# A change to a kernel

A Trainium2 kernel in Tile for eight cores. Each change is traced through the code before it is run; then its result is given, and at the end why.

## The reference

~~~python
import math
import jax, jax.numpy as jnp
from jax import lax
import numpy as np
D_MODEL = 1024
BATCH = 1
SEQ = 512
DEPTH = 1
D_MIX = D_MODEL
HGRN_HEADS = 4
HGRN_HEAD_DIM = 128
D_HGRN = HGRN_HEADS * HGRN_HEAD_DIM
HGRN_CHUNK = 64
TMLP_GROUPS = 4
TMLP_GROUP_DIM = 128
D_TMLP = TMLP_GROUPS * TMLP_GROUP_DIM
TMLP_CHUNK = 128
D_IN = 4 * D_HGRN + 2 * D_TMLP
N_EXPERT_GROUPS = 4
EXPERTS_PER_GROUP = 8
N_EXPERTS = N_EXPERT_GROUPS * EXPERTS_PER_GROUP
TOP_K_IN_GROUP = 2
D_EXPERT = 256
RMS_EPS = 1e-6
LN_EPS = 1e-5
F_FLOOR = 1e-30
kernel_name = "hybrid_hgrn2_tokenmlp_hmoe"
def rmsnorm(x, gain):
    x32 = x.astype(jnp.float32)
    y = x32 * lax.rsqrt(jnp.mean(x32 * x32, axis=-1, keepdims=True) + RMS_EPS)
    return y.astype(x.dtype) * gain
def hgrn2_mixer(q_raw, f_raw, i_raw, g_raw, lower_bound, g_norm):
    B, T, _ = q_raw.shape
    H, K, C = HGRN_HEADS, HGRN_HEAD_DIM, HGRN_CHUNK
    nC = T // C
    q = jax.nn.silu(q_raw.astype(jnp.float32))
    lb = lower_bound.astype(jnp.float32)
    f = lb + (1.0 - lb) * jax.nn.sigmoid(f_raw.astype(jnp.float32))
    log_f = jnp.log(jnp.maximum(f, F_FLOOR))
    k = 1.0 - f
    v = i_raw.astype(jnp.float32)
    def to_chunks(a):
        return a.reshape(B, nC, C, H, K).transpose(1, 0, 3, 2, 4)
    mask = jnp.tril(jnp.ones((C, C), dtype=bool))[:, :, None]
    def step(S, inp):
        qc, kc, vc, lfc = inp
        b = jnp.cumsum(lfc, axis=2)
        inter = jnp.einsum('bhtk,bhkv->bhtv', qc * jnp.exp(b), S)
        diff = b[:, :, :, None, :] - b[:, :, None, :, :]
        decay = jnp.where(mask, jnp.exp(jnp.where(mask, diff, 0.0)), 0.0)
        attn = jnp.einsum('bhtk,bhsk,bhtsk->bhts', qc, kc, decay)
        o = inter + jnp.einsum('bhts,bhsv->bhtv', attn, vc)
        b_end = b[:, :, -1, :]
        S = jnp.exp(b_end)[..., None] * S + jnp.einsum(
            'bhsk,bhsv->bhkv', kc * jnp.exp(b_end[:, :, None, :] - b), vc)
        return S, o
    S0 = jnp.zeros((B, H, K, K), jnp.float32)
    _, o = lax.scan(step, S0, (to_chunks(q), to_chunks(k), to_chunks(v), to_chunks(log_f)))
    o = o.transpose(1, 0, 3, 2, 4).reshape(B, T, H, K)
    o = rmsnorm(o, g_norm.astype(jnp.float32))
    g = jax.nn.silu(g_raw.astype(jnp.float32)).reshape(B, T, H, K)
    return (o * g).reshape(B, T, D_HGRN).astype(q_raw.dtype)
def token_mlp_mixer(u_raw, v_raw, ln_g, ln_b, w_s, b_s):
    B, T, _ = u_raw.shape
    G, Cg, P = TMLP_GROUPS, TMLP_GROUP_DIM, TMLP_CHUNK
    nC = T // P
    u = jax.nn.gelu(u_raw, approximate=False).reshape(B, nC, P, G, Cg)
    v = jax.nn.gelu(v_raw, approximate=False).reshape(B, nC, P, G, Cg)
    v32 = v.astype(jnp.float32)
    mu = jnp.mean(v32, axis=-1, keepdims=True)
    var = jnp.mean(jnp.square(v32 - mu), axis=-1, keepdims=True)
    vn = ((v32 - mu) * lax.rsqrt(var + LN_EPS)).astype(v.dtype)
    vn = vn * ln_g.reshape(G, Cg) + ln_b.reshape(G, Cg)
    w = jnp.where(jnp.tril(jnp.ones((P, P), dtype=bool))[None], w_s, 0.0)
    mixed = jnp.einsum('gts,bnsgc->bntgc', w, vn) + b_s.T[None, None, :, :, None]
    return (u * mixed).reshape(B, T, D_TMLP)
def hierarchical_moe(h, w_router_group, w_router_expert, w_gate, w_up, w_down):
    B, T, D = h.shape
    hf = h.reshape(B * T, D)
    p_group = jax.nn.softmax(jnp.einsum('nd,dg->ng', hf, w_router_group).astype(jnp.float32), axis=-1)
    g_idx = jnp.argmax(p_group, axis=-1)
    p_sel = jnp.max(p_group, axis=-1)
    e_logits = jnp.einsum('nd,de->ne', hf, w_router_expert).astype(jnp.float32)
    e_logits = e_logits.reshape(-1, N_EXPERT_GROUPS, EXPERTS_PER_GROUP)
    in_group = jnp.take_along_axis(e_logits, g_idx[:, None, None], axis=1)[:, 0, :]
    top_vals, top_idx = lax.top_k(in_group, TOP_K_IN_GROUP)
    w_top = p_sel[:, None] * jax.nn.softmax(top_vals, axis=-1)
    e_idx = g_idx[:, None] * EXPERTS_PER_GROUP + top_idx
    combine = jnp.sum(jax.nn.one_hot(e_idx, N_EXPERTS, dtype=jnp.float32) * w_top[..., None], axis=1)
    combine = combine.astype(h.dtype).reshape(B, T, N_EXPERTS)
    def per_sequence(args):
        hb, cb = args
        hid = jax.nn.silu(jnp.einsum('td,edf->tef', hb, w_gate)) * jnp.einsum('td,edf->tef', hb, w_up)
        return jnp.einsum('tef,efd->td', hid * cb[..., None], w_down)
    return lax.map(per_sequence, (h, combine))
def setup_float32(seed: int = 0) -> dict:
    key = jax.random.key(0)
    ks = jax.random.split(key, 20)
    f32 = jnp.float32
    nrm = lambda k, shape, scale: jax.random.normal(k, shape, f32) * scale
    gain = lambda k, shape: 1.0 + 0.05 * jax.random.normal(k, shape, f32)
    P = TMLP_CHUNK
    return {
        "x": jax.random.normal(ks[0], (BATCH, SEQ, D_MODEL), f32),
        "lb_logits": nrm(ks[1], (DEPTH, D_HGRN), 0.5),
        "norm_mix": gain(ks[2], (DEPTH, D_MODEL)),
        "w_in": nrm(ks[3], (DEPTH, D_MODEL, D_IN), D_MODEL ** -0.5),
        "hgrn_norm": gain(ks[4], (DEPTH, HGRN_HEAD_DIM)),
        "tmlp_ln_g": gain(ks[5], (DEPTH, D_TMLP)),
        "tmlp_ln_b": nrm(ks[6], (DEPTH, D_TMLP), 0.02),
        "w_spatial": nrm(ks[7], (DEPTH, TMLP_GROUPS, P, P), 0.5 * P ** -0.5),
        "b_spatial": 1.0 + nrm(ks[8], (DEPTH, TMLP_GROUPS, P), 0.05),
        "w_out": nrm(ks[9], (DEPTH, D_MIX, D_MODEL), D_MIX ** -0.5),
        "norm_ffn": gain(ks[10], (DEPTH, D_MODEL)),
        "w_router_group": nrm(ks[11], (DEPTH, D_MODEL, N_EXPERT_GROUPS), D_MODEL ** -0.5),
        "w_router_expert": nrm(ks[12], (DEPTH, D_MODEL, N_EXPERTS), D_MODEL ** -0.5),
        "w_gate": nrm(ks[13], (DEPTH, N_EXPERTS, D_MODEL, D_EXPERT), D_MODEL ** -0.5),
        "w_up": nrm(ks[14], (DEPTH, N_EXPERTS, D_MODEL, D_EXPERT), D_MODEL ** -0.5),
        "w_down": nrm(ks[15], (DEPTH, N_EXPERTS, D_EXPERT, D_MODEL), D_EXPERT ** -0.5),
        "norm_final": gain(ks[16], (D_MODEL,)),
    }
def reference_float32(x, lb_logits, norm_mix, w_in, hgrn_norm, tmlp_ln_g, tmlp_ln_b, w_spatial, b_spatial,
              w_out, norm_ffn, w_router_group, w_router_expert, w_gate, w_up, w_down, norm_final):
    p = jax.nn.softmax(lb_logits.astype(jnp.float32), axis=0)
    lower_bounds = jnp.cumsum(p, axis=0) - p[0:1]
    splits = [D_HGRN, 2 * D_HGRN, 3 * D_HGRN, 4 * D_HGRN, 4 * D_HGRN + D_TMLP]
    for layer in range(DEPTH):
        h = rmsnorm(x, norm_mix[layer])
        z = jnp.einsum('btd,de->bte', h, w_in[layer])
        q_r, f_r, i_r, g_r, u_r, v_r = jnp.split(z, splits, axis=-1)
        y_hgrn = hgrn2_mixer(q_r, f_r, i_r, g_r, lower_bounds[layer], hgrn_norm[layer])
        y_tmlp = token_mlp_mixer(u_r, v_r, tmlp_ln_g[layer], tmlp_ln_b[layer],
                                 w_spatial[layer], b_spatial[layer])
        y = jnp.concatenate([y_hgrn, y_tmlp], axis=-1)
        x = x + jnp.einsum('bte,ed->btd', y, w_out[layer])
        h = rmsnorm(x, norm_ffn[layer])
        x = x + hierarchical_moe(h, w_router_group[layer], w_router_expert[layer],
                                 w_gate[layer], w_up[layer], w_down[layer])
    return rmsnorm(x, norm_final)
_drawn_inputs = setup_float32
def setup_float32(seed=0):
    import zlib
    import numpy as np
    out = dict(_drawn_inputs(seed))
    spreads = {}
    factors = {'tmlp_ln_g': 2.734, 'tmlp_ln_b': 5.56}
    for name, (base, spread) in spreads.items():
        noise = np.random.default_rng([zlib.crc32(name.encode()), seed]).standard_normal(out[name].shape)
        drawn = base * np.exp(spread * noise) if base else spread * noise
        out[name] = __import__('jax').numpy.asarray(drawn.astype(out[name].dtype))
    for name, factor in factors.items():
        out[name] = (out[name] * factor).astype(out[name].dtype)
    return out
def setup_inputs():
    return {k: jnp.asarray(v).astype(jnp.bfloat16) for k, v in setup_float32(0).items()}
def reference(**inputs):
    out = reference_float32(**{k: v.astype(jnp.float32) for k, v in inputs.items()})
    return jax.tree.map(lambda v: v.astype(jnp.bfloat16), out)
~~~

## The kernel

This version passes the check below. Parts that the changes do not touch are left out, as marked.

~~~python
import numpy as np
import ml_dtypes
import concourse.bass as bass
import concourse.tile as tile
from concourse import mybir
BF = mybir.dt.bfloat16
F32 = mybir.dt.float32
ACT = mybir.ActivationFunctionType
ALU = mybir.AluOpType
AX = mybir.AxisListType
GROUPS = [list(range(8))]
STEP = 64
EPS_RMS = 1e-6
EPS_LN = 1e-5
LOGF_FLOOR = -69.07755278982137
def input_shard_spec():
    s8 = ("core_a", "core_b", "hbm")
    return {
        "w_gate": (None, s8, None, None),
        "w_up": (None, s8, None, None),
        "w_down": (None, s8, None, None),
    }
def _consts():
    P = 128
    cols = []
    off = {}
    def add(name, arr):
        off[name] = sum(c.shape[1] for c in cols)
        cols.append(np.asarray(arr, np.float32).reshape(P, -1))
    i = np.arange(P)
    s, t = i[:, None], i[None, :]
    M = np.zeros((P, 8, P))
    for l in range(7):
        m = 1 << l
        mid = (i // (2 * m)) * 2 * m + m
        right = i >= mid
        q = (s >= mid[None, :]) & (s <= t)
        k = (s > t) & (s < mid[None, :])
        M[:, l, :] = np.where(right[None, :], q, k)
    M[:, 7, :] = s <= t
    add("M", M)
# ... lines 42 to 44 left out
    mask = np.zeros((P, 6, 32))
    sl = (i % 32)[:, None]
    tl = np.arange(32)[None, :]
    for l in range(5):
        m = 1 << l
# ... lines 50 to 52 left out
    add("mask", mask)
    add("bm", (i[:, None] // 32 == i[None, :] // 32))
    add("iota", np.broadcast_to(np.repeat(np.arange(1, 65), 4)[None, :], (P, 256)))
    arr = np.concatenate(cols, 1).astype(ml_dtypes.bfloat16)
    idb = np.eye(P).astype(ml_dtypes.bfloat16)
    f32c = np.concatenate([(s % 64 == t % 64) / 1024.0, np.eye(P)], 1).astype(np.float32)
    return arr, off, idb, f32c
def kernel(tc, ins, outs):
# ... lines 61 to 72 left out
    with es:
        W = es.enter_context(tc.tile_pool(name="W", bufs=1))
        S = es.enter_context(tc.tile_pool(name="S", bufs=1))
        PS = es.enter_context(tc.tile_pool(name="PS", bufs=8, space=bass.MemoryType.PSUM))
# ... lines 77 to 86 left out
        def psum(shape, dt=F32):
            return PS.tile(shape, dt, tag="b", name="b")
# ... lines 89 to 91 left out
        xn = W.tile([128, 4, 1024], BF, name="xn")
        idt = W.tile([128, 128], BF, name="idt")
        cb = W.tile([128, carr.shape[1]], BF, name="cb")
        wA = W.tile([128, 6, 8, 128], BF, name="wA")
        gmb = W.tile([128, 8], BF, name="gmb")
        def load_w(idx, col):
            nc.sync.dma_start(
                out=wA[:, idx], in_=win[:, bass.ds(hd * 128 + col, 128)].rearrange("(p k) c -> p k c", k=8)
            )
        D = nc.sync.dma_start
# ... lines 102 to 105 left out
        FF, II, QQ, GG, UU, VV = range(6)
# ... lines 107 to 110 left out
        jt = W.tile([128, 1], F32, name="jt")
        D(out=jt[:], in_=j_dram[bass.ds(jj, 1), :, :].rearrange("o p f -> p (o f)"))
        load_w(GG, 1536)
        wsn = W.tile([128, 128], BF, name="wsn")
        D(out=wsn[:], in_=ins["w_spatial"][0, bass.ds(hd, 1), :, :].rearrange("o t s -> (o t) s"))
        load_w(VV, 2560)
        lng = W.tile([128, 128], BF, name="lng")
        D(out=lng[:], in_=ins["tmlp_ln_g"][0, bass.ds(hd * 128, 128)].partition_broadcast(128))
        lnb = W.tile([128, 128], BF, name="lnb")
        D(out=lnb[:], in_=ins["tmlp_ln_b"][0, bass.ds(hd * 128, 128)].partition_broadcast(128))
        vb2 = W.tile([128, 2], BF, name="vb2")
# ... lines 122 to 124 left out
        wo = W.tile([128, 8, 1024], BF, name="wo")
        wod = ins["w_out"][0].rearrange("(k p) d -> p k d", p=128)
        cf = W.tile([128, 256], F32, name="cf")
        xo = W.tile([128, 512], BF, name="xo")
        wrg = W.tile([128, 4, 2, 4], BF, name="wrg")
        wre = W.tile([128, 4, 2, 32], BF, name="wre")
        gfc = W.tile([128, 2, 2, 2], BF, name="gfc")
        gf = W.tile([128, 512], BF, name="gf")
        gl = W.tile([128, 512], BF, name="gl")
        D(out=wo[:, 4:8], in_=wod[:, 4:8])
        for dh in range(2):
            D(
                out=xo[dh * 64 : dh * 64 + 64, :],
                in_=xf.rearrange("(c t) d -> c t d", t=128)[:, bass.ds(pid * 16, 16), dh * 512 : dh * 512 + 512],
            )
        D(out=wo[:, 0:4], in_=wod[:, 0:4])
        D(out=cf[:], in_=p_dram[:])
        wg = W.tile([128, 4, 8, 256], BF, name="wg")
# ... lines 143 to 145 left out
        D(out=gfc[:], in_=ins["norm_ffn"][0].rearrange("(h q p b) -> p (h q) b", h=2, q=2, b=2))
        for dh in range(2):
            D(
                out=gf[dh * 64 : dh * 64 + 64, :],
                in_=ins["norm_ffn"][0, dh * 512 : dh * 512 + 512].partition_broadcast(64),
            )
        wu = W.tile([128, 4, 8, 256], BF, name="wu")
        wd = W.tile([128, 2, 2, 2, 4, 256], BF, name="wd")
        wd_in = ins["w_down"][0].rearrange("e (k p) (h q f) -> q k h p e f", p=128, h=2, q=2)
        def load_g(e):
            nc.sync.dma_start(out=wg[:, e], in_=ins["w_gate"][0, e].rearrange("(k p) f -> p k f", p=128))
        def load_u(e):
            nc.sync.dma_start(out=wu[:, e], in_=ins["w_up"][0, e].rearrange("(k p) f -> p k f", p=128))
        def load_e(e):
            load_g(e)
            load_u(e)
        def C(name, n=128):
            return cb[:, off[name] : off[name] + n]
# ... lines 164 to 166 left out
        A = W.tile([128, 2, 128], BF, name="A")
        zero = W.tile([128, 256], BF, name="zero")
        nc.vector.memset(zero[:], 0.0)
        epsr = W.tile([128, 1], F32, name="epsr")
        nc.vector.memset(epsr[:], EPS_RMS)
        mhalf = W.tile([128, 4], F32, name="mhalf")
        nc.gpsimd.memset(mhalf[:], -0.5)
        pwarm = S.tile([128, 4], F32, name="pwarm")
        nc.gpsimd.tensor_tensor(pwarm[:], mhalf[:], mhalf[:], ALU.mult)
        nc.gpsimd.tensor_tensor(pwarm[:], pwarm[:], mhalf[:], ALU.pow)
        def rsq(name, dst, src, scale, eps):
            n = src.shape[-1]
            tmp = S.tile([128, n], F32, name=name)
            nc.vector.tensor_scalar(tmp[:], src, scale, eps, ALU.mult, ALU.add)
            return nc.gpsimd.tensor_tensor(dst, tmp[:], mhalf[:, 0:n], ALU.pow)
        def in_order(*insts):
            for first, then in zip(insts, insts[1:]):
                tc.add_manual_dep(
                    then.ins,
                    first.ins.name,
                    mybir.DependencyInfo(mybir.DependencyClass.NoSync, mybir.DependencyReason.DATA),
                    reason="Pool order",
                )
        def rsq_act(name, dst, src, scale):
            n = src.shape[-1]
            tmp = S.tile([128, n], F32, name=name)
            nc.scalar.activation(out=tmp[:], in_=src, func=ACT.Ln, scale=scale, bias=epsr[:])
            nc.scalar.activation(out=dst, in_=tmp[:], func=ACT.Exp, scale=-0.5)
        def warm(n, dep=None):
            pw = psum([128, 256])
            for i in range(n):
                src = zero[:] if dep is None else dep
                nc.tensor.matmul(
                    pw[:, 0 : src.shape[-1]], lhsT=zero[:, 0:128], rhs=src, start=True, stop=True
                )
        warm(18, zero[:, 0:256])
        gmix = W.tile([128, 8], F32, name="gmix")
        nc.vector.tensor_copy(gmix[:], gmb[:])
        ssq = S.tile([128, 4], F32, name="ssq")
        rst = S.tile([128, 4], F32, name="rst")
        nrst = S.tile([128, 4], F32, name="nrst")
        hrst = S.tile([128, 4], F32, name="hrst")
        junk = S.tile([128, 1024], BF, name="junk")
        QE = S.tile([128, 2, 8, 128], BF, name="QE")
        junk2 = QE[:, 0].rearrange("p l t -> p (l t)")
        xT = S.tile([128, 8, 512], BF, name="xT")
        def xpose(c0):
            for k2 in range(4):
# ... lines 215 to 221 left out
                for kk in range(2):
# ... lines 223 to 226 left out
                    else:
                        nc.vector.tensor_scalar(dst, p[:, kk, :], gmix[:, k : k + 1], None, ALU.mult)
        def rowsq(c0):
            nc.scalar.activation(out=junk[:], in_=xn[:, c0, :], func=ACT.Square, accum_out=ssq[:, c0 : c0 + 1])
            nc.vector.tensor_tensor_reduce(
                junk2, xn[:, c0 + 1, :], xn[:, c0 + 1, :], 1.0, 0.0, ALU.mult, ALU.add, ssq[:, c0 + 1 : c0 + 2]
            )
        def proj(dst, c, idx):
            for k in range(8):
                nc.tensor.matmul(
                    dst, lhsT=xT[:, k, c * 128 : c * 128 + 128], rhs=wA[:, idx, k], start=(k == 0), stop=(k == 7)
                )
        def proj2(c0, idx):
            z = psum([128, 2, 128])
            for ci in range(2):
                proj(z[:, ci], c0 + ci, idx)
            return z
# ... lines 244 to 247 left out
        rsq_act("rs", rst[:], ssq[:], 1.0 / 1024)
        nc.vector.tensor_scalar(nrst[:], rst[:], -1.0, None, ALU.mult)
        nc.gpsimd.tensor_scalar(hrst[:], rst[:], 0.5, None, ALU.mult)
        kb = S.tile([128, 4, 128], BF, name="kb")
        lf = S.tile([128, 4, 128], BF, name="lf")
        vb = S.tile([128, 4, 128], BF, name="vb")
        fe = S.tile([128, 4, 128], F32, name="fe")
        fL = S.tile([128, 4, 128], F32, name="fL")
        fs = S.tile([128, 4, 128], F32, name="fs")
        def fexp(c0, zf):
            for ci in range(2):
                nc.scalar.activation(
                    out=fe[:, c0 + ci], in_=zf[:, ci], func=ACT.Exp, scale=nrst[:, c0 + ci : c0 + ci + 1]
                )
        def vpath(c0, zi):
            for ci in range(2):
                c = c0 + ci
                nc.scalar.activation(out=vb[:, c], in_=zi[:, ci], func=ACT.Copy, scale=rst[:, c : c + 1])
        E = S.tile([128, 2, 8, 128], BF, name="E")
        KE = S.tile([128, 2, 7, 128], BF, name="KE")
        qe = S.tile([128, 2, 128], F32, name="qe")
        qL = S.tile([128, 2, 128], F32, name="qL")
        qb = S.tile([128, 2, 128], BF, name="qb")
        kT = S.tile([128, 2, 128], BF, name="kT")
        qT = S.tile([128, 2, 128], BF, name="qT")
        def flog(c0):
            sl = slice(c0, c0 + 2)
            nc.scalar.activation(out=fL[:, sl], in_=fe[:, sl], func=ACT.Ln, bias=1.0)
        def fmin(c0):
            sl = slice(c0, c0 + 2)
            eng = nc.vector if c0 else nc.gpsimd
            eng.tensor_scalar(fe[:, sl], fe[:, sl], float(2.0**60), None, ALU.min)
        def fsig(c0):
            sl = slice(c0, c0 + 2)
            nc.scalar.activation(out=fs[:, sl], in_=fL[:, sl], func=ACT.Exp, scale=-1.0)
        def flf(c0, zf):
            sl = slice(c0, c0 + 2)
            for ci in range(2):
                c = c0 + ci
                nc.vector.scalar_tensor_tensor(lf[:, c], zf[:, ci], nrst[:, c : c + 1], fL[:, c], ALU.mult, ALU.max)
            nc.vector.tensor_scalar(lf[:, sl], lf[:, sl], -LOGF_FLOOR, None, ALU.min)
        def fk(c0):
            sl = slice(c0, c0 + 2)
            eng = nc.vector if c0 else nc.gpsimd
            eng.tensor_scalar(kb[:, sl], fs[:, sl], -1.0, 1.0, ALU.mult, ALU.add)
        def decay(ci, hf):
            pd = psum([128, 4, 128])
            nc.tensor.matmul(
                pd[:],
                lhsT=lf[:, 2 + ci],
                rhs=cb[:, off["M"] + hf * 512 : off["M"] + hf * 512 + 512],
                start=True,
                stop=True,
            )
            nc.scalar.activation(out=E[:, ci, hf * 4 : hf * 4 + 4], in_=pd[:], func=ACT.Exp, scale=-1.0)
        def ke_mul(ci):
            nc.vector.tensor_mul(KE[:, ci], E[:, ci, 0:7], kT[:, ci].unsqueeze(1).broadcast_to([128, 7, 128]))
        def qe_mul(ci):
            nc.vector.tensor_mul(QE[:, ci], E[:, ci], qT[:, ci].unsqueeze(1).broadcast_to([128, 8, 128]))
# ... lines 307 to 316 left out
        for ci in range(2):
            c = 2 + ci
            nc.scalar.activation(out=qe[:, ci], in_=zq[:, ci], func=ACT.Exp, scale=nrst[:, c : c + 1])
        nc.vector.tensor_scalar(qe[:], qe[:], float(2.0**60), None, ALU.min)
        fsig(2)
        decay(0, 0)
# ... lines 323 to 331 left out
        wT = W.tile([128, 128], BF, name="wT")
        nc.vector.tensor_mul(wT[:], pws[:], C("incl"))
        zi_h = proj2(0, II)
        for ci in range(2):
            c = 2 + ci
            nc.vector.scalar_tensor_tensor(
                qb[:, ci], zq[:, ci], rst[:, c : c + 1], qL[:, ci], ALU.mult, ALU.mult
            )
        nc.vector.tensor_copy(kT[:], pkT[:])
# ... lines 341 to 350 left out
        for l0, l1 in ((0, 4), (4, 7)):
            nc.gpsimd.tensor_tensor(
                KE[:, 1, l0:l1],
                E[:, 1, l0:l1],
                kT[:, 1].unsqueeze(1).broadcast_to([128, l1 - l0, 128]),
                ALU.mult,
            )
        ke_mul(0)
# ... lines 359 to 365 left out
        am = S.tile([128, 2, 6, 32], BF, name="am")
        ad = S.tile([128, 2, 32], BF, name="ad")
        Ab = S.tile([128, 2, 4, 32], BF, name="Ab")
# ... lines 369 to 392 left out
        nc.tensor.matmul(pk[:, 1, :], lhsT=C("suf"), rhs=lf[:, 1], start=True, stop=True)
        nc.tensor.matmul(pk[:, 2, :], lhsT=C("suf"), rhs=lf[:, 2], start=True, stop=True)
        ke = S.tile([128, 3, 128], BF, name="ke")
        nc.scalar.activation(out=ke[:], in_=pk[:], func=ACT.Exp, scale=-1.0)
        nc.scalar.preload_act_table_set("gelu_and_others")
        zg = proj2(2, GG)
        scores(1)
        prs = psum([128, 1])
        nc.tensor.matmul(prs[:], lhsT=wT[:], rhs=C("ones", 1), start=True, stop=True)
        vcol = W.tile([128, 2], F32, name="vcol")
        nc.gpsimd.tensor_copy(vcol[:], vb2[:])
        rs_w = S.tile([128, 1], F32, name="rs_w")
        nc.vector.tensor_copy(rs_w[:], prs[:])
        B2 = S.tile([128, 128], F32, name="B2")
        nc.gpsimd.tensor_scalar(B2[:], lnb[:], rs_w[:], vcol[:, 0:1], ALU.mult, ALU.add)
        kd = S.tile([128, 3, 128], BF, name="kd")
        nc.vector.tensor_mul(kd[:], ke[:], kb[:, 0:3])
        uv = S.tile([128, 2, 2, 128], F32, name="uv")
        def gelu(m, z):
            for ci in range(2):
                nc.scalar.activation(out=uv[:, m, ci], in_=z[:, ci], func=ACT.Gelu, scale=rst[:, 2 + ci : 3 + ci])
        gelu(0, zv)
        pu = psum([128, 2, 128])
        nc.tensor.matmul(pu[:, 0], lhsT=kd[:, 0], rhs=vb[:, 0], start=True, stop=False)
        nc.tensor.matmul(pu[:, 0], lhsT=kd[:, 1], rhs=vb[:, 1], start=False, stop=True)
        nc.tensor.matmul(pu[:, 1], lhsT=kd[:, 2], rhs=vb[:, 2], start=True, stop=True)
        zu = proj2(2, UU)
        warm(5)
        bst = S.tile([128, 2, 6], F32, name="bst")
        mv = S.tile([128, 2, 2], F32, name="mv")
        lnr = S.tile([128, 2], F32, name="lnr")
        vn = S.tile([128, 2, 128], BF, name="vn")
        S0 = S.tile([128, 128], BF, name="S0")
        S1 = S.tile([128, 128], BF, name="S1")
        bend = S.tile([128, 1], F32, name="bend")
        for ci in range(2):
            nc.vector.tensor_mul(am[:, ci], sc[ci][:], C("mask", 192).rearrange("p (l t) -> p l t", t=32))
        for ci in range(2):
            nc.vector.bn_stats(bst[:, ci], uv[:, 0, ci])
        for ci in range(2):
            with nc.allow_low_precision(reason="scores feed a bf16 matmul"):
                nc.vector.tensor_reduce(ad[:, ci], am[:, ci].rearrange("p l t -> p t l"), AX.X, ALU.add)
        for ci in range(2):
            nc.vector.bn_aggr(mv[:, ci], bst[:, ci])
        for ci in range(2):
            nc.vector.tensor_mul(
                Ab[:, ci],
                C("bm").rearrange("p (b t) -> p b t", t=32),
                ad[:, ci].unsqueeze(1).broadcast_to([128, 4, 32]),
            )
        pool_ln = rsq("lnt", lnr[:], mv[:, :, 1], 1.0, EPS_LN)
        nc.vector.tensor_scalar(S0[:], pu[:, 0], jt[:], None, ALU.mult)
        nc.vector.tensor_copy(bend[:], E[:, 0, 7, 127:128])
        for ci in range(2):
            nc.vector.tensor_add(A[:, ci], xc[:, ci], Ab[:, ci].rearrange("p b t -> p (b t)"))
        nc.vector.scalar_tensor_tensor(S1[:], S0[:], bend[:], pu[:, 1], ALU.mult, ALU.add)
        th = S.tile([128, 2, 128], F32, name="th")
        gs_ = S.tile([128, 2, 128], F32, name="gs_")
        for ci in range(2):
            c = 2 + ci
            nc.scalar.activation(out=th[:, ci], in_=zg[:, ci], func=ACT.Tanh, scale=hrst[:, c : c + 1])
            nc.scalar.activation(out=gs_[:, ci], in_=zg[:, ci], func=ACT.Copy, scale=hrst[:, c : c + 1])
        pool_th = nc.gpsimd.tensor_tensor(th[:], th[:], gs_[:], ALU.mult)
        pool_gs = nc.gpsimd.tensor_tensor(gs_[:], th[:], gs_[:], ALU.add)
        ysend = S.tile([128, 2, 256], BF, name="ysend")
        oss = S.tile([128, 2], F32, name="oss")
        orr = S.tile([128, 2], F32, name="orr")
        po = psum([128, 2, 128])
        warm(5)
        for ci in range(2):
            nc.tensor.matmul(po[:, ci], lhsT=QE[:, ci, 7], rhs=(S0 if ci == 0 else S1)[:], start=True, stop=False)
            nc.tensor.matmul(po[:, ci], lhsT=A[:, ci], rhs=vb[:, 2 + ci], start=False, stop=True)
        warm(5)
        gelu(1, zu)
        ulg = S.tile([128, 2, 128], F32, name="ulg")
        uB = S.tile([128, 2, 128], F32, name="uB")
        nc.vector.tensor_tensor(ulg[:], uv[:, 1], lng[:].unsqueeze(1).broadcast_to([128, 2, 128]), ALU.mult)
        for ci in range(2):
            nc.scalar.activation(out=junk[:, 0:128], in_=po[:, ci], func=ACT.Square, accum_out=oss[:, ci : ci + 1])
        for ci in range(2):
            nc.vector.tensor_scalar(
                vn[:, ci], uv[:, 0, ci], mv[:, ci, 0:1], lnr[:, ci : ci + 1], ALU.subtract, ALU.mult
            )
        nc.vector.tensor_tensor(uB[:], uv[:, 1], B2[:].unsqueeze(1).broadcast_to([128, 2, 128]), ALU.mult)
        pool_or = rsq("orq", orr[:], oss[:], 1.0 / 128, EPS_RMS)
        in_order(pool_ln, pool_th, pool_gs, pool_or)
        pm = psum([128, 2, 128])
        nc.tensor.matmul(pm[:], lhsT=wT[:], rhs=vn[:], start=True, stop=True)
        warm(12, vn[:].rearrange("p c f -> p (c f)"))
        ug = S.tile([128, 2, 128], F32, name="ug")
        nc.vector.tensor_mul(ug[:], pm[:], ulg[:])
        nc.vector.tensor_add(ysend[:, :, 128:256], ug[:], uB[:])
        for ci in range(2):
            nc.vector.scalar_tensor_tensor(
                ysend[:, ci, 0:128], po[:, ci], orr[:, ci : ci + 1], gs_[:, ci], ALU.mult, ALU.mult
            )
        warm(6, ysend[:, 0])
        wr32 = W.tile([128, 8, 36], F32, name="wr32")
        gk = gfc[:].rearrange("p h q b -> p (h q b)").unsqueeze(2)
        for t, c0, n in ((wrg, 0, 4), (wre, 4, 32)):
            nc.gpsimd.tensor_tensor(
                wr32[:, :, c0 : c0 + n], t[:].rearrange("p k b c -> p (k b) c"), gk.broadcast_to([128, 8, n]), ALU.mult
            )
        nc.vector.tensor_copy(wu[0:1, 0, 0, 0:1], ysend[0:1, 1, 0:1])
        load_u(0)
        load_e(1)
        recv = S.tile([32, 8, 256], BF, name="recv")
        with tc.collective(replica_groups=GROUPS, shared_outs=[recv[:]], sems=1) as cc:
            (sem,) = cc.sems
            inc = cc.remote_dma_broadcast_einops(
                recv[:], ysend[:], remote_sem=sem, rearrange="R (S a) c f -> S (c a) R f", sizes={"S": 8, "a": 16}
            )
            cc.wait_inc(sem, inc, acquire=[recv[:]])
        nc.scalar.preload_act_table_set("natural_log_exp_and_others")
        yT = S.tile([128, 8, 64], BF, name="yT")
        for half in (1, 0):
            pyt = psum([128, 4, 64], BF)
            for r in range(8):
                h, j = r // 2, r % 2
                nc.tensor.transpose(
                    pyt[:, h, 32 * j : 32 * j + 32], recv[:, r, half * 128 : half * 128 + 128], ident[0:32, 0:32]
                )
            if half:
                nc.scalar.copy(yT[:, 4:8], pyt[:])
            else:
                nc.vector.tensor_scalar(yT[:, 0:4], pyt[:], vcol[:, 1:2], None, ALU.mult)
        x1 = S.tile([128, 512], F32, name="x1")
        s1 = S.tile([128, 2], F32, name="s1")
        x1g = S.tile([128, 512], F32, name="x1g")
        r1 = S.tile([128, 1], F32, name="r1")
        pr1 = psum([128, 1])
        phT = [psum([128, 2, 128]) for _ in range(2)]
        x1T = S.tile([128, 2, 2, 128], F32, name="x1T")
        for q in range(2):
            px = psum([128, 256])
            for i, k in enumerate((4, 5, 6, 7, 0, 1, 2, 3)):
                for dh in range(2):
                    nc.tensor.matmul(
                        px[dh * 64 : dh * 64 + 64, :],
                        lhsT=yT[:, k],
                        rhs=wo[:, k, dh * 512 + q * 256 : dh * 512 + q * 256 + 256],
                        start=(i == 0),
                        stop=(i == 7),
                    )
            qs = slice(256 * q, 256 * q + 256)
            nc.vector.tensor_add(x1[:, qs], px[:], xo[:, qs])
            nc.scalar.activation(out=junk[:, 0:256], in_=x1[:, qs], func=ACT.Square, accum_out=s1[:, q : q + 1])
            nc.gpsimd.tensor_tensor(x1g[:, qs], x1[:, qs], gf[:, qs], ALU.mult)
        for q in range(2):
            for b in range(2):
                nc.tensor.transpose(phT[q][:, b], x1[:, q * 256 + b : q * 256 + 256 : 2], ident32)
            if q == 0:
                nc.vector.tensor_copy(x1T[:, q], phT[q][:])
        for q in range(2):
            nc.tensor.matmul(pr1[:], lhsT=prt, rhs=s1[:, q : q + 1], start=(q == 0), stop=(q == 1))
        rsq_act("r1t", r1[:], pr1[:], 1.0)
        nc.vector.tensor_copy(x1T[:, 1], phT[1][:])
        hb = S.tile([128, 512], BF, name="hb")
        nc.vector.tensor_scalar(hb[:], x1g[:], r1[:], None, ALU.mult)
        plg = psum([64, 36])
        for k in range(8):
            h, q, b = k // 4, (k // 2) % 2, k % 2
            nc.tensor.matmul(
                plg[:], lhsT=x1T[:, q, b, h * 64 : h * 64 + 64], rhs=wr32[:, k], start=(k == 0), stop=(k == 7)
            )
        warm(28, hb[:, 0:256])
        lg = S.tile([64, 36], F32, name="lg")
        nc.vector.tensor_scalar(lg[:], plg[:], r1[0:64], None, ALU.mult)
        mx = S.tile([64, 1], F32, name="mx")
        nc.vector.tensor_reduce(mx[:], lg[:, 0:4], AX.X, ALU.max)
        pen = S.tile([64, 4], F32, name="pen")
        nc.vector.tensor_scalar(pen[:], lg[:, 0:4], mx[:], -1e30, ALU.is_lt, ALU.mult)
        em = S.tile([64, 4, 8], F32, name="em")
        nc.vector.tensor_add(
            em[:], lg[:, 4:36].rearrange("p (g e) -> p g e", e=8), pen[:].unsqueeze(2).broadcast_to([64, 4, 8])
        )
        emf = em[:].rearrange("p g e -> p (g e)")
        t8 = S.tile([64, 8], F32, name="t8")
        nc.vector.max(t8[:], emf)
        nt = S.tile([64, 2], F32, name="nt")
        nc.vector.tensor_scalar(nt[:, 0:1], t8[:, 0:1], -1.0, None, ALU.mult)
        nc.vector.tensor_scalar(nt[:, 1:2], mx[:], -1.0, None, ALU.mult)
        ee = S.tile([64, 32], F32, name="ee")
        nc.scalar.activation(out=ee[:], in_=emf, func=ACT.Exp, bias=nt[:, 0:1])
        ge = S.tile([64, 4], F32, name="ge")
        gs = S.tile([64, 1], F32, name="gs")
        nc.scalar.activation(out=ge[:], in_=lg[:, 0:4], func=ACT.Exp, bias=nt[:, 1:2], accum_out=gs[:])
        sel = S.tile([64, 32], F32, name="sel")
        den = S.tile([64, 1], F32, name="den")
        nc.vector.scalar_tensor_tensor(sel[:], emf, t8[:, 1:2], ee[:], ALU.is_ge, ALU.mult, accum_out=den[:])
        nc.vector.tensor_mul(den[:], den[:], gs[:])
        nc.vector.reciprocal(den[:], den[:])
        comb = S.tile([64, 32], BF, name="comb")
        nc.vector.tensor_scalar(comb[:], sel[:], den[:], None, ALU.mult)
        hall = S.tile([128, 4, 1024], BF, name="hall")
        call = S.tile([128, 4, 32], BF, name="call")
        with tc.collective(replica_groups=GROUPS, shared_outs=[hall[:], call[:]], sems=2) as cc:
            tot = 0
            for dh in range(2):
                tot += cc.remote_dma_broadcast_einops(
                    hall[:, :, dh * 512 : dh * 512 + 512],
                    hb[dh * 64 : dh * 64 + 64, :],
                    remote_sem=cc.sems[0],
                    repeat="R (c a) f -> S (R a) c f",
                    sizes={"c": 4, "a": 16},
                )
            inc = cc.remote_dma_broadcast_einops(
                call[:], comb[:], remote_sem=cc.sems[1], repeat="R (c a) f -> S (R a) c f", sizes={"c": 4, "a": 16}
            )
            cc.wait_inc(cc.sems[1], inc, acquire=[call[:]])
            cc.wait_inc(cc.sems[0], tot, acquire=[hall[:]])
        nc.vector.tensor_copy(wg[0:1, 2, 0, 0:1], call[0:1, 0, 0:1])
        for e in (2, 3):
            load_e(e)
        for q in range(2):
            for h in range(2):
                for k in range(2):
                    nc.sync.dma_start(out=wd[:, q, k, h], in_=wd_in[q, k, h])
        for dh in range(2):
            D(
                out=gl[dh * 64 : dh * 64 + 64, :],
                in_=ins["norm_final"][dh * 512 : dh * 512 + 512].partition_broadcast(64),
            )
        nc.scalar.preload_act_table_set("silu_and_others")
        mk = S.tile([128, 4, 4], BF, name="mk")
        nc.vector.tensor_scalar(mk[:], call[:, :, bass.ds(pid * 4, 4)], 0.0, None, ALU.is_gt)
        pp = psum([128, 4, 4])
        nc.tensor.matmul(pp[:], lhsT=C("incl"), rhs=mk[:], start=True, stop=False, skip_group_check=True)
        for c in range(3):
            nc.tensor.matmul(
                pp[:, c + 1 : 4],
                lhsT=C("ones"),
                rhs=mk[:, c : c + 1, :].broadcast_to([128, 3 - c, 4]),
                start=False,
                stop=(c == 2),
                skip_group_check=True,
            )
        posb = S.tile([128, 4, 4], BF, name="posb")
        nc.vector.tensor_mul(posb[:], pp[:], mk[:])
        pcnt = psum([128, 4])
        for c in range(4):
            nc.tensor.matmul(pcnt[:], lhsT=C("ones"), rhs=mk[:, c], start=(c == 0), stop=(c == 3))
        part = S.tile([128, 4, 2, 2, 256], BF, name="part")
        G = S.tile([128, 4, 64, 4], BF, name="G")
        Gw = S.tile([128, 4, 64, 4], BF, name="Gw")
        iota4 = C("iota", 256).rearrange("p (s e) -> p s e", e=4)
        for c in range(4):
            nc.vector.tensor_tensor(
                G[:, c], iota4, posb[:, c].unsqueeze(1).broadcast_to([128, 64, 4]), ALU.is_equal
            )
        cmax = S.tile([128, 1], F32, name="cmax")
        nc.vector.tensor_reduce(cmax[:], pcnt[:], AX.X, ALU.max)
        cint = S.tile([128, 1], mybir.dt.int32, name="cint")
        nc.vector.tensor_copy(cint[:], cmax[:])
        posf = S.tile([128, 4, 4], F32, name="posf")
        nc.vector.tensor_mul(posf[:], pp[:], mk[:])
        cl = S.tile([128, 4, 4], BF, name="cl")
        nc.vector.tensor_copy(cl[:], call[:, :, bass.ds(pid * 4, 4)])
        for c in range(4):
            nc.vector.tensor_mul(Gw[:, c], G[:, c], cl[:, c].unsqueeze(1).broadcast_to([128, 64, 4]))
        for e4 in range(4):
            nc.vector.tensor_scalar(
                posf[:, :, e4], posf[:, :, e4], STEP / 4 * (e4 + 1) - STEP, None, ALU.add
            )
        px_add = wA[:, 0:4].rearrange("p i k c -> p (i k c)").rearrange("p (c q h f) -> p c q h f", c=4, q=2, h=2)
        x1h, x1l = xT[:, 6], xT[:, 7]
        nc.vector.tensor_copy(x1h, x1[:])
        def clear(c):
            nc.vector.memset(px_add[:, c], 0.0)
        xg = S.tile([128, 8, 256], BF, name="xg")
        for k2 in range(4):
            pg = psum([128, 2, 256])
            for kk in range(2):
                k = 2 * k2 + kk
                for c in range(4):
                    nc.tensor.matmul(
                        pg[:, kk],
                        lhsT=hall[:, c, k * 128 : k * 128 + 128],
                        rhs=G[:, c].rearrange("p s e -> p (s e)"),
                        start=(c == 0),
                        stop=(c == 3),
                    )
            if k2 % 2 == 0:
                nc.scalar.copy(xg[:, 2 * k2 : 2 * k2 + 2], pg[:])
            else:
                nc.vector.tensor_copy(xg[:, 2 * k2 : 2 * k2 + 2], pg[:])
            if k2 == 1:
                nc.vector.tensor_sub(x1l, x1[:], x1h)
                clear(0)
        xge = xg[:].rearrange("p k (s e) -> p k e s", e=4)
        def overflow_step(e):
            G2 = wA[:, 4, 0:2].rearrange("p k c -> p (k c)").rearrange("p (c s) -> p c s", c=4)
            Gw2 = wA[:, 4, 2:4].rearrange("p k c -> p (k c)").rearrange("p (c s) -> p c s", c=4)
            xs2 = wA[0:64, 5].rearrange("p k c -> p (k c)")
            xg2 = xT[:, 0].rearrange("p (k s) -> p k s", k=8)
            gwt2 = xT[0:64, 1].rearrange("p (c t) -> p c t", c=4)
            hs2 = xT[0:64, 2, 0:256]
            hid2 = xT[:, 3, 0:128].rearrange("p (f s) -> p f s", f=2)
            ysl2 = xT[0:64, 4:6]
            sg2 = E[0:64, 0, 0:2].rearrange("p l t -> p (l t)")
            nc.vector.tensor_scalar(posf[:], posf[:], -float(STEP) / 4, None, ALU.add)
            nc.vector.tensor_copy(posb2[:], posf[:, :, bass.ds(e, 1)].rearrange("p c o -> p (c o)"))
            nc.vector.tensor_copy(clb[:], cl[:, :, bass.ds(e, 1)].rearrange("p c o -> p (c o)"))
            nc.vector.tensor_tensor(
                G2,
                iota4[:, :, 0].unsqueeze(1).broadcast_to([128, 4, 64]),
                posb2[:].unsqueeze(2).broadcast_to([128, 4, 64]),
                ALU.is_equal,
            )
            nc.vector.tensor_mul(Gw2, G2, clb[:].unsqueeze(2).broadcast_to([128, 4, 64]))
            for j in range(2):
                pg = psum([128, 512])
                for c in range(4):
                    nc.tensor.matmul(
                        pg[0:64, :],
                        lhsT=G2[:, c],
                        rhs=hall[:, c, 512 * j : 512 * j + 512],
                        start=(c == 0),
                        stop=(c == 3),
                    )
                nc.vector.tensor_copy(xs2[:, 512 * j : 512 * j + 512], pg[0:64, :])
            pxt = psum([128, 8, 64], BF)
            for k in range(8):
                nc.tensor.transpose(pxt[:, k], xs2[:, k * 128 : k * 128 + 128], ident[0:64, 0:64])
            nc.vector.tensor_copy(xg2, pxt[:])
            pgt = psum([128, 4, 128], BF)
            for c in range(4):
                nc.tensor.transpose(pgt[0:64, c], Gw2[:, c], ident)
            nc.vector.tensor_copy(gwt2, pgt[0:64])
            ph = psum([128, 2, 256])
            for mi, wm in enumerate((wg, wu)):
                for k in range(8):
                    nc.tensor.matmul(
                        ph[0:64, mi],
                        lhsT=xg2[:, k],
                        rhs=wm[:, bass.ds(e, 1), k].rearrange("p o m -> p (o m)"),
                        start=(k == 0),
                        stop=(k == 7),
                    )
            nc.scalar.activation(out=sg2, in_=ph[0:64, 0], func=ACT.Silu)
            nc.vector.tensor_mul(hs2, sg2, ph[0:64, 1])
            pht = psum([128, 2, 64], BF)
            for f in range(2):
                nc.tensor.transpose(pht[:, f], hs2[:, f * 128 : f * 128 + 128], ident[0:64, 0:64])
            nc.vector.tensor_copy(hid2, pht[:])
            for q in range(2):
                pys = psum([128, 2, 256])
                for h in range(2):
                    for f in range(2):
                        nc.tensor.matmul(
                            pys[0:64, h],
                            lhsT=hid2[:, f],
                            rhs=wd[:, q, f, h, bass.ds(e, 1)].rearrange("p o m -> p (o m)"),
                            start=(f == 0),
                            stop=(f == 1),
                        )
                nc.vector.tensor_copy(ysl2[:, q], pys[0:64].rearrange("p h m -> p (h m)"))
            for q in range(2):
                for c in range(4):
                    ps = psum([128, 512])
                    nc.tensor.matmul(ps[:], lhsT=gwt2[:, c], rhs=ysl2[:, q], start=True, stop=True)
                    pxs = px_add[:, c, q].rearrange("p h m -> p (h m)")
                    nc.vector.tensor_add(pxs, ps[:], pxs)
        clb = S.tile([128, 4], BF, name="clb")
        posb2 = S.tile([128, 4], BF, name="posb2")
        ov = nc.values_load(
            cint[0:1, 0:1],
            min_val=0,
            max_val=512,
        )
        hid = S.tile([128, 4, 2, 64], BF, name="hid")
        sg = S.tile([128, 4, 2, 64], F32, name="sg")
        gwt = S.tile([128, 2, 4, 128], BF, name="gwt")
        for e in range(4):
            ph = psum([128, 4, 64])
            order = [(mi, f, k) for k in range(8) for mi in range(2) for f in range(2)]
            for i, (mi, f, k) in enumerate(order):
                nc.tensor.matmul(
                    ph[:, mi * 2 + f],
                    lhsT=(wg, wu)[mi][:, e, k, f * 128 : f * 128 + 128],
                    rhs=xge[:, k, e],
                    start=(i == 0),
                    stop=(i == len(order) - 1),
                    skip_group_check=True,
                )
            nc.scalar.activation(out=sg[:, e], in_=ph[:, 0:2], func=ACT.Silu)
            nc.vector.tensor_mul(hid[:, e], sg[:, e], ph[:, 2:4])
            for c in ((1, 2), (3,), (), ())[e]:
                clear(c)
            if e == 0:
                pgt = psum([128, 2, 4, 128], BF)
                for c in range(4):
                    for e4 in range(4):
                        nc.tensor.transpose(
                            pgt[64 * (e4 % 2) : 64 * (e4 % 2) + 64, e4 // 2, c], Gw[:, c, :, e4], ident
                        )
                nc.scalar.copy(gwt[:], pgt[:])
        with tc.If(ov > STEP):
            with tc.For_i(0, (ov - 1) // STEP * 4, 1) as t:
                overflow_step(t % 4)
        ysl = S.tile([128, 2, 2, 2, 256], BF, name="ysl")
        rc3 = S.tile([128, 2, 8, 256], BF, name="rc3")
        s2 = S.tile([128, 2], F32, name="s2")
        x2g = S.tile([128, 2, 256], F32, name="x2g")
# ... lines 797 to 831 left out
        def combine(q):
            pz = psum([128, 256])
            for i, part1 in enumerate((x1h, x1l)):
                nc.tensor.matmul(pz[:], lhsT=ident, rhs=part1[:, 256 * q : 256 * q + 256], start=(i == 0), stop=False)
            for r in range(8):
                nc.tensor.matmul(pz[:], lhsT=ident, rhs=rc3[:, q, r], start=False, stop=(r == 7))
            nc.scalar.activation(out=junk[:, 0:256], in_=pz[:], func=ACT.Square, accum_out=s2[:, q : q + 1])
            nc.vector.tensor_mul(x2g[:, q], pz[:], gl[:, 256 * q : 256 * q + 256])
# ... lines 840 to 847 left out
        scatter(1, 1)
        with tc.collective(replica_groups=GROUPS, shared_outs=[rc3[:]], sems=2) as cc:
            tots = []
            for q in range(2):
                tot = 0
                for h, c0, n in ((0, 0, 4), (1, 0, 4)) if q == 0 else ((0, 0, 4), (1, 0, 2), (1, 2, 2)):
                    p0 = h * 64 + c0 * 16
                    tot += cc.remote_dma_broadcast_einops(
                        rc3[p0 : p0 + n * 16, q],
                        part[:, c0 : c0 + n, q, h],
                        remote_sem=cc.sems[q],
                        rearrange="R (S a) c f -> S (c a) R f",
                        sizes={"S": 8, "a": 16},
                    )
                tots.append(tot)
            for q in range(2):
                cc.wait_inc(cc.sems[q], tots[q], acquire=[rc3[:, q]])
        combine(0)
        combine(1)
# ... lines 867 to 869 left out
        r2 = S.tile([128, 1], F32, name="r2")
        rsq_act("r2q", r2[:], pf[:], 1.0)
        ob = S.tile([128, 512], BF, name="ob")
        nc.vector.tensor_scalar(ob[:], x2g[:].rearrange("p q f -> p (q f)"), r2[:], None, ALU.mult)
        oall = [xn[:, :, dh * 512 : dh * 512 + 512] for dh in range(2)]
        with tc.collective(replica_groups=GROUPS, shared_outs=[xn[:]], sems=2) as cc:
            incs = []
            for dh in range(2):
                incs.append(
                    cc.remote_dma_broadcast_einops(
                        oall[dh],
                        ob[dh * 64 : dh * 64 + 64, :],
                        remote_sem=cc.sems[dh],
                        repeat="R (c a) f -> S (R a) c f",
                        sizes={"c": 4, "a": 16},
                    )
                )
            for dh in range(2):
                cc.wait_inc(cc.sems[dh], incs[dh], acquire=[oall[dh]])
        for dh in range(2):
            nc.sync.dma_start(
                out=out[0][:, dh * 512 : dh * 512 + 512].rearrange("(c p) d -> p c d", p=128), in_=oall[dh]
            )
~~~

## The check

Each version is built for the chip and then run in the instruction-level simulator with its race detector on. The run must end, and the outputs must be finite and agree with the reference within bounds. A version can fail by a data race, a semaphore race, a deadlock, NaN or inf, wrong values, a read of memory that it has not written, or a refusal by the build. The simulator fills memory that was never written with NaN and refuses most reads of bytes that still belong to an earlier tile. Tile gives a tile its slot at its first write; tiles of one tag take their slots in the order in which the code first writes them, while other ready work may be reordered; a deadlock over slots is found when the kernel is built.

## Change 1, to the kernel above

~~~diff
--- before.py
+++ after.py
@@ -580,25 +580,28 @@
         sel = S.tile([64, 32], F32, name="sel")
         den = S.tile([64, 1], F32, name="den")
         nc.vector.scalar_tensor_tensor(sel[:], emf, t8[:, 1:2], ee[:], ALU.is_ge, ALU.mult, accum_out=den[:])
-        nc.vector.tensor_mul(den[:], den[:], gs[:])
-        nc.vector.reciprocal(den[:], den[:])
         comb = S.tile([64, 32], BF, name="comb")
-        nc.vector.tensor_scalar(comb[:], sel[:], den[:], None, ALU.mult)
+        nc.vector.tensor_scalar(comb[:], sel[:], den[:], gs[:], ALU.mult, ALU.mult)
         hall = S.tile([128, 4, 1024], BF, name="hall")
         call = S.tile([128, 4, 32], BF, name="call")
         with tc.collective(replica_groups=GROUPS, shared_outs=[hall[:], call[:]], sems=2) as cc:
             tot = 0
-            for dh in range(2):
+            for dh, f0, n in ((0, 0, 512), (1, 0, 256), (1, 256, 256)):
+                if f0:
+                    inc = cc.remote_dma_broadcast_einops(
+                        call[:],
+                        comb[:],
+                        remote_sem=cc.sems[1],
+                        repeat="R (c a) f -> S (R a) c f",
+                        sizes={"c": 4, "a": 16},
+                    )
                 tot += cc.remote_dma_broadcast_einops(
-                    hall[:, :, dh * 512 : dh * 512 + 512],
-                    hb[dh * 64 : dh * 64 + 64, :],
+                    hall[:, :, dh * 512 + f0 : dh * 512 + f0 + n],
+                    hb[dh * 64 : dh * 64 + 64, f0 : f0 + n],
                     remote_sem=cc.sems[0],
                     repeat="R (c a) f -> S (R a) c f",
                     sizes={"c": 4, "a": 16},
                 )
-            inc = cc.remote_dma_broadcast_einops(
-                call[:], comb[:], remote_sem=cc.sems[1], repeat="R (c a) f -> S (R a) c f", sizes={"c": 4, "a": 16}
-            )
             cc.wait_inc(cc.sems[1], inc, acquire=[call[:]])
             cc.wait_inc(cc.sems[0], tot, acquire=[hall[:]])
         nc.vector.tensor_copy(wg[0:1, 2, 0, 0:1], call[0:1, 0, 0:1])
~~~

### Trace

1. Hunk by hunk, in order.
 - Removed: `nc.vector.tensor_mul(den[:], den[:], gs[:])` and `nc.vector.reciprocal(den[:], den[:])`, both on `den`, an F32 [64, 1] tile of pool `S`.
 - Changed: `comb` goes from `sel` times `den` with one scalar to `nc.vector.tensor_scalar(comb[:], sel[:], den[:], gs[:], ALU.mult, ALU.mult)`, with two per-partition scalars. Output is BF [64, 32].
 - Changed: the loop of `hb` sends has three trips, `(0, 0, 512), (1, 0, 256), (1, 256, 256)`, all counted in `tot` on `cc.sems[0]`.
 - Moved: the `call` broadcast on `cc.sems[1]` goes from after the loop into the trip where `f0` is nonzero, ahead of that trip's own send.
 - The two `cc.wait_inc` lines are unaltered. No tile, tag or PSUM bank is added.

2. The new instruction's operands. `sel` is [64, 32] F32 and `comb` is [64, 32] BF, both in SBUF from partition 0. `den[:]` and `gs[:]` are [64, 1] F32. The Trainium skill, on VectorE scalar operands, requires two [P, 1] scalars of one instruction to share a dtype, and F32 with F32 does. There is one tensor input, so the rule on two inputs in different quadrants is not in play. As an instruction it is legal.

3. Who writes `den` and `gs` before this read? `den` comes from `accum_out=den[:]` of the `scalar_tensor_tensor` just above, on the same engine. `gs` comes from `accum_out=gs[:]` of the ScalarE activation that makes `ge`. Formerly the removed `tensor_mul` read `gs` and so carried the wait on ScalarE. Does that wait vanish with it? The new instruction names `gs[:]` itself, and Tile tracks a read-after-write from the operands, pointer scalars included. The same-engine read of `den` after its accumulator write is likewise a tracked dependency. Both reads stay ordered.

4. The arithmetic, with one token. What does the reference want? `w_top = p_sel * softmax(top_vals)`.
 - With the group maximum as `mx`, `p_sel` = exp(0) / sum of exp(l - mx) = 1 / `gs`.
 - `ee` is exp(emf - t8[0]), so `sel` holds 1 for the top expert, exp(v2 - v1) for the second and 0 elsewhere. `den` is their sum.
 - The softmax weight is `sel` / `den`, so the wanted combine is `sel` / (`den` * `gs`).
 The old lines formed `den * gs`, took the reciprocal and multiplied, which is exactly that.

5. Does the new line still divide anywhere? Both operators are `ALU.mult`, and the `reciprocal` is gone, so the result is `sel * den * gs`. Could another line invert `den` or `gs` beforehand? `den` is written only by the `accum_out`, a plain sum, and `gs` only by the activation's `accum_out`, also a plain sum. In the printed lines neither name is written again. So each weight is off by the factor (`den * gs`) squared.
 - Take v2 - v1 = -0.7, so that `sel` = 1 and 0.5 and `den` = 1.5. Take group logits that give `gs` = 2. Wanted weights: 0.333 and 0.167. Written weights: 3.0 and 1.5, nine times larger.
 - Bounds: `den` lies in (1, 2] and `gs` in (1, 4], so the factor lies between 1 and 64. It is near 1 only for a token that is almost certain of both choices, which router weights at D_MODEL ** -0.5 scale do not give in general.

6. Does the error reach an output? `call` receives `comb`, `cl` copies this core's four columns, and `Gw` multiplies `G` by `cl`. `Gw` is then transposed into `gwt`; the `scatter` lines are left out, but in `overflow_step` the same-purpose `gwt2` weights the scattered expert rows. The MoE term is added to `x1` in `combine`. The final rmsnorm scales a whole row, so it cannot undo a change in the ratio of the MoE term to the residual.
 The expert output before weighting is of order a few tenths per element against a residual near 1, so growing its weight about ninefold changes the sum's direction greatly. `mk` tests only `is_gt` 0.0, so routing, `pcnt` and `ov` stay as they were. All factors are finite and at most 8 times `sel`, so nothing overflows. The finding is finite, wrong numbers.

7. The send loop by hand.
 - Trip 1: `dh` = 0, `f0` = 0, `n` = 512. Destination `hall[:, :, 0:512]`, source `hb[0:64, 0:512]`. `f0` is false, so no `call` send.
 - Trip 2: `dh` = 1, `f0` = 0. Destination `hall[:, :, 512:768]`, source `hb[64:128, 0:256]`.
 - Trip 3: `dh` = 1, `f0` = 256. The `call` send is issued once and sets `inc`. Then destination `hall[:, :, 768:1024]`, source `hb[64:128, 256:512]`.
 Columns 0 to 1023 are covered once with no overlap. The 64 source rows split as c = 4 by a = 16, and with eight ranks R * a = 128 partitions, which matches the destination.

8. Can a wait be met by a different increment? `cc.sems[0]` gets only the three `hb` sends and `tot` sums all three increments. `cc.sems[1]` gets only the `call` send and `inc` is its one value. Is the full total awaited before `hall` is read? `cc.wait_inc(cc.sems[0], tot, acquire=[hall[:]])` asks for the sum, so arrival order among the sends does not matter.

9. Does sending `call` between two `hb` sends create a cycle? `comb` depends on `plg`, `lg` and `sel`, all computed locally. None of them needs `hall` or `call`, so the sends cannot wait on what they deliver. Trip 3 merely follows `comb`.

10. Weighing. The riskiest structural part, the split broadcast, closes on the summed `tot` and on disjoint slices. The removed reciprocal is certain on every schedule and touches every routed token: weights become `sel * den * gs` in place of `sel / (den * gs)`. The forecast is that the run ends with finite outputs that disagree with the reference beyond the bounds.

Verdict before the run: it gives wrong values (chance of passing: 3 in 100).

### Result

The version gave wrong values.

~~~text
AssertionError: relative error 8.559360e-01 > 2e-2
assert 0.8559359670167171 < 0.02
~~~

## Trying a fix

Steps 4 and 5 found this fault: `comb` becomes `sel * den * gs`. The relative error 8.559360e-01 against 2e-2 fits it. A repair must supply both inverses; inverting `gs` beside `sel` keeps the fused two-scalar line and leaves only one reciprocal after `den`.

~~~diff
--- before.py
+++ after.py
@@ -580,5 +580,7 @@
         sel = S.tile([64, 32], F32, name="sel")
         den = S.tile([64, 1], F32, name="den")
+        nc.vector.reciprocal(gs[:], gs[:])
         nc.vector.scalar_tensor_tensor(sel[:], emf, t8[:, 1:2], ee[:], ALU.is_ge, ALU.mult, accum_out=den[:])
+        nc.vector.reciprocal(den[:], den[:])
         comb = S.tile([64, 32], BF, name="comb")
         nc.vector.tensor_scalar(comb[:], sel[:], den[:], gs[:], ALU.mult, ALU.mult)
~~~

The fused line now multiplies `sel` by the inverses of `den` and `gs`, the wanted weight, differing from the first kernel only in fp32 rounding before the BF store. Both sums are at least about 1, so neither inverse overflows, and no tile is added. The remaining risk is a fault in the split `hb` sends that the wrong values hid; their slices are disjoint and `tot` sums all three, so a pass is likely. Chance of passing: 94 in 100.

The patched version passed the check.

The run confirms that inverting both sums before the fused line cures the fault; the patched version was not run on a chip. It gives up the change's saving of two instructions: two reciprocals and a multiply stand where the first kernel had a multiply, a reciprocal and a multiply. The split sends and the moved `call` send stay. `nc.vector.reciprocal(gs[:], gs[:])` could equally stand after the `sel` line. The run does not test the split sends alone.

## Why change 1 failed

The deciding rule is the code's arithmetic: the reference divides by both sums, and two `ALU.mult` give that quotient only if the product of the two scalars is 1 / (`den` * `gs`). Before the change, `nc.vector.reciprocal(den[:], den[:])` on the product `den * gs` supplied this. Nothing here depends on the simulator's schedule, so a chip would compute the same wrong weights.

The trace in hindsight. The forecast was right, and step 5 decided it, with step 6 carrying the error to the output. Step 6 partly rested on the left-out `scatter` lines, and its size for the expert output, "a few tenths per element", was an estimate; the result shows that the error is large. The patched version keeps the three `hb` sends and the moved `call` send, and it passes, which settles the doubts of steps 7 to 9 for the simulator only.

To carry over. When a rewrite folds several scalar operations into one instruction, write out the formula before and after with one set of numbers, and check that each removed inversion still happens somewhere, before the new instruction, in it or after it.
